# A change to a kernel

A Trainium2 kernel in raw Bass. Each change is traced through the code before it is run; then its result is given, and at the end why.

## The inputs

From the reference program:

~~~python
D_MODEL = 1024
BATCH = 1
SEQ = 512
DEPTH = 1
DEC_BATCH = 8
DEC_SEQ = 1
PAST_LEN = 2048
PAGE_SIZE = 128
F32 = jnp.float32
EPS = 1e-6
N_META = 16
N_BRANCH = 4
BRANCH_W = D_MODEL // N_BRANCH
HA = 4
DVA = BRANCH_W // HA
DQA = DVA // 2
QBLK = 128
HB = 4
DKB = BRANCH_W // HB
DVB = BRANCH_W // HB
RET_CHUNK = 128
ROPE_BASE = 10000.0
WC = BRANCH_W
HC = 4
BWC = WC // HC
CONV_W = 4
LRU_C = 8.0
HD = 4
DVD = BRANCH_W // HD
DKD = DVD // 2
GLA_RANK = 16
GLA_TAU = 16.0
GLA_CHUNK = 16
N_GROUPS = 4
EXP_PER_GROUP = 4
N_EXPERTS = N_GROUPS * EXP_PER_GROUP
TOP_K_IN = 2
D_EXPERT = 256
SPLITS = (HA * 2 * DQA, HA * 2 * DQA, HA * DVA,
          HB * DKB, HB * DKB, HB * DVB, HB * DVB,
          WC, WC,
          HD * DKD, HD * DKD, HD * DVD, HD * DVD, GLA_RANK)
IN_W = sum(SPLITS)
kernel_name = 'hybrid_diffattn_retention_rglru_gla_hmoe_step'
~~~

The reference program's inputs, by name, type and shape:

~~~text
x_prompt: float32 [1, 512, 1024]
x_sample: float32 [8, 1, 1024]
cache_k_a: float32 [1, 160, 128, 4, 64]
cache_v_a: float32 [1, 160, 128, 4, 64]
state_ret: float32 [1, 8, 4, 64, 64]
state_lru_h: float32 [1, 8, 256]
state_lru_conv: float32 [1, 8, 3, 256]
state_gla: float32 [1, 8, 4, 32, 64]
page_table: int32 [8, 16]
meta: float32 [16, 1024]
norm1: float32 [1, 1024]
w_in: float32 [1, 1024, 3088]
qn: float32 [1, 32]
kn: float32 [1, 32]
lam: float32 [1, 4, 32]
an: float32 [1, 64]
rn: float32 [1, 64]
conv_w: float32 [1, 4, 256]
conv_b: float32 [1, 256]
lru_wa: float32 [1, 4, 64, 64]
lru_ba: float32 [1, 256]
lru_wx: float32 [1, 4, 64, 64]
lru_bx: float32 [1, 256]
lru_lam: float32 [1, 256]
gla_w2: float32 [1, 16, 128]
gla_b: float32 [1, 128]
gn: float32 [1, 64]
w_branch: float32 [1, 4, 256, 1024]
w_merge: float32 [1, 1024, 4096]
b_merge: float32 [1, 4096]
w_out: float32 [1, 1024, 1024]
norm2: float32 [1, 1024]
rg_w: float32 [1, 1024, 4]
rg_b: float32 [1, 4]
re_w: float32 [1, 1024, 16]
re_b: float32 [1, 16]
ex_w1: float32 [1, 16, 1024, 256]
ex_w3: float32 [1, 16, 1024, 256]
ex_w2: float32 [1, 16, 256, 1024]
~~~

## The kernel

This version passes the check below. Parts that the changes do not touch are left out, as marked.

~~~python
from contextlib import ExitStack
import concourse.bass as bass
from concourse import mybir
F32 = mybir.dt.float32
I32 = mybir.dt.int32
ALU = mybir.AluOpType
ACT = mybir.ActivationFunctionType
X = mybir.AxisListType.X
P = 128
DM = 1024
KT = DM // P
META, SEQ, DEC = 16, 512, 8
L = META + SEQ
T = L + DEC
HT = T // 2
N = SEQ + DEC
HN = N // 2
NB = 5
# ... lines 19 to 23 left out
SLOTS = PAGES + 1
# ... lines 25 to 31 left out
RB = N // NB
WCH = 1280
RING = 6
# ... lines 35 to 37 left out
C_ID, C_PERM, C_B32, C_B64, C_ONE = 0, 128, 256, 384, 512
C_SEL = 640
C_COS = C_SEL + 159
C_SIN = C_COS + T
C_DT = C_SIN + T
# ... lines 43 to 46 left out
C_EPS = C_NEW + 1
C_LT = C_EPS + 1
C_IO = C_LT + P
C_W = C_IO + 16
V_N1, V_QN, V_KN, V_AN, V_RN, V_GN = 0, 16, 17, 18, 19, 20
V_CW, V_CB, V_BA, V_BX, V_LL, V_GB, V_BM, V_RB = 22, 30, 32, 34, 36, 38, 39, 71
V_LAM, V_ST = 91, 219
V_WA = V_ST + 64
V_WX = V_WA + 256
V_RW = V_WX + 256
V_DA = V_RW + 160
V_G2 = V_DA + 128
V_W = V_G2 + 128
PROJ = (["AQ0", "AQ1", "AK0", "AK1", "V0", "AMS0", "AMS1", "AMS2", "AMS3", "V1",
# ... lines 61 to 68 left out
CHUNKS = ["AQ0", "AQ1", "AK0", "AK1", "V0", "V1", "BQ0", "BQ1", "BK0", "BK1",
          "BG0", "BG1", "V2", "V3", "CX0", "CX1", "CG0", "CG1", "DQ", "DK", "DV0", "DV1", "DR0", "DR1"]
N_IN = len(CHUNKS)
MERGES = [f"G{n}{m}" for n in "BCAD" for m in range(KT)]
# ... lines 73 to 76 left out
GT = {name: i + 1 for i, name in enumerate(["v"] + list(range(16)) + ["k", "u", "so", "o0", "o1"])}
# ... lines 78 to 80 left out
CH = CHUNKS + MERGES + ["DP0", "DP1"] + [f"WO{m}" for m in range(KT)]
CAT = {name: i for i, name in enumerate(CH)}
def program(nc, w_in, w_mg, w_dp, w_out, w_13, w_2, x_d, n2_d, xT_d, const_d, vec_d, ret0_d, gla0_d, kc, vc, pt, o):
    with ExitStack() as ctx:
        def sb(name, cols, dt=F32):
            return ctx.enter_context(nc.sbuf_tensor(name, [P, cols], dt))
        def sem(name):
            return ctx.enter_context(nc.semaphore(name))
# ... lines 89 to 95 left out
        cst = sb("cst", C_W)
        vec = sb("vec", V_W)
        xn = sb("xn", KT * T)
        ring = sb("ring", RING * WCH)
        sgd = sb("sgd", KT * N)
        qk = sb("qk", 8 * T)
        bg, cg, dr = sb("bg", 2 * T), sb("cg", 2 * T), sb("dr", 2 * T)
        cx = sb("cx", 2 * (L + 3))
        dqk = sb("dqk", 2 * T + 16)
        dv = sb("dv", 2 * T)
        ea = sb("ea", 1024)
        vtok = sb("vtok", NB * 512)
        br = sb("br", 8 * N)
        kv = sb("kv", SLOTS * 256)
        tmp = sb("tmp", 4288)
        qb = sb("qb", 2144)
        sgt = sb("sgt", 2 * N)
        g0 = sb("g0", 512)
# ... lines 114 to 116 left out
        ps = ctx.enter_context(nc.psum_tensor("ps", [P, 8, 512], F32))
        def cc(at, n=1, rows=slice(0, P)):
            return cst[rows, at:at + n]
        def vv(at, n=1, rows=slice(0, P)):
            return vec[rows, at:at + n]
        def view(t, off, *dims):
            n = 1
            for d in dims:
                n *= d
            a = t[:, off:off + n]
            if len(dims) == 1:
                return a
            names = "abcd"[:len(dims)]
            return a.rearrange(f"p ({' '.join(names)}) -> p {' '.join(names)}", **dict(zip(names[1:], dims[1:])))
        ident = cc(C_ID, P)
# ... lines 132 to 134 left out
        acc = view(qk, 0, KT, N)
# ... lines 136 to 162 left out
        sc = small[:, 136:200]
# ... lines 164 to 168 left out
        W = view(cst, C_DT, DEC, SLOTS, 4)
        qk8 = sgt[0:DEC, 0:512]
        ones, eps0 = qb[:, 0:P], sc[:, 60:61]
        fold4 = sc[:, 56:60]
        dg = view(br, 4 * N, 2, T)
        la, cum = view(ea, 0, T), view(ea, META, SEQ)
        gS, gD = view(ea, 544, 4, 64), view(ea, 800, 4)
        kdm, es = view(ea, 816, META), view(ea, 832, DEC)
        lev = view(tmp, 0, 3, 2, SEQ)
        vtd, vtm = view(tmp, 6 * SEQ, 4, 256), vtok[0:META, 2048:2304]
        kdt, kdtm = view(qb, 2 * T, 4, P), vtok[0:META, 2304:2304 + P]
        vbs = view(qb, 2 * T + 512, 64, DEC)
        am = view(vtok, 0, H, 4, P)
# ... lines 182 to 191 stand in the diff
        tot = view(dr, 320, NB, NE)
# ... lines 193 to 199 stand in the diff
        yb = [view(ring, 4 * DM + DM * i, 2, 512) for i in range(2)]
# ... lines 201 to 208 stand in the diff
        ld_c, ld_v, ld_s = sem("ld_c"), sem("ld_v"), sem("ld_s")
        ld_rs, ld_q = sem("ld_rs"), sem("ld_q")
        x_sq = sem("x_sq")
        xms, xsd, xn_ok = sem("xms"), sem("xsd"), sem("xn_ok")
        pj, pj_free = sem("pj"), sem("pj_free")
# ... lines 214 to 223 left out
        mg, mg_used = sem("mg"), sem("mg_used")
# ... lines 225 to 228 left out
        s_mxt, s_mxm, s_tot = [(smp_t, i + 1) for i in range(3)]
        a_raw, a_osq, sr_ok, s_av = sem("a_raw"), sem("a_osq"), sem("sr_ok"), sem("s_av")
        la_z, s_dv = sem("la_z"), sem("s_dv")
        vb_ld, msk_ok = sem("vb_ld"), sem("msk_ok")
        gla_t, gla_v, g_exp, g_so_ev = sem("gla_t"), sem("gla_v"), sem("g_exp"), sem("g_so_ev")
# ... lines 234 to 241 stand in the diff
        m_xe, m_yst = [sem("m_xe0"), sem("m_xe1")], [sem("m_yst0"), sem("m_yst1")]
        m_t, m_tev, m_h1, m_si, m_h = sem("m_t"), sem("m_tev"), sem("m_h1"), sem("m_si"), sem("m_h")
        m_ht, m_htev, m_y, m_ya, m_yd = sem("m_ht"), sem("m_htev"), sem("m_y"), sem("m_ya"), sem("m_yd")
        o_go, o_ld, o_t, o_tev, o_h1 = sem("o_go"), sem("o_ld"), sem("o_t"), sem("o_tev"), sem("o_h1")
# ... lines 246 to 262 left out
        def fold(a, w):
            return a.rearrange("p (a b) -> p a b", a=2)
        POOL_OUTS = 2
        @block.sync
        def _(sp):
            def reader_done(c):
# ... lines 269 to 273 left out
                elif name.startswith("WO"):
                    sp.wait_ge(wo_rd[int(name[2])], 1)
                else:
                    sp.wait_ge(pj, AT[name] + 1)
            def chunk(c):
# ... lines 279 to 281 left out
                if name in CHUNKS:
                    src, n = w_in[c], 1024
                elif name in MERGES:
                    src, n = w_mg[c - N_IN], 1280
                elif name.startswith("DP"):
                    src, n = w_dp[int(name[2])], 1024
                else:
                    src, n = w_out[int(name[2])], 1024
                s = c % RING
                sp.dma_start(ring[:, s * WCH:s * WCH + n], src).then_inc(w_ld[s], 16)
            def cache(j):
                b, half, is_v = j % 16 // 2, j % 2, j // 16
# ... lines 294 to 298 left out
                src = vc if is_v else kc
                for g, page in enumerate(pages):
                    sp.dma_start(kvb[half][:, g, :], src[bass.ds(page, 1), :, :].rearrange("a p c -> (a p) c"))\
                      .then_inc(kv_ld[half], 16)
# ... lines 303 to 305 left out
            for i in range(4):
                two = slice(2 * i, 2 * i + 2)
                sp.dma_start(xraw[:, two, :], xT_d[:, two, :]).then_inc(ld_x[i], 16)
# ... lines 309 to 312 left out
            sp.dma_start(cst[:, :], const_d).then_inc(ld_c, 16)
# ... lines 314 to 316 left out
            sp.dma_start(g0[:, :], gla0_d).then_inc(ld_s, 16)
            def chunks_to(c, end):
                for i in range(c, end):
                    chunk(i)
                return end
# ... lines 322 to 329 left out
            sp.dma_start(qbc, scr_qk[:, 0:256].partition_broadcast(P)).then_inc(ld_q, 16)
# ... lines 331 to 340 left out
            c = chunks_to(c, CAT["GB0"] + RING)
# ... lines 342 to 345 left out
            for h in range(H):
                sp.dma_start(rv[64 * (h % 2):64 * (h % 2) + 64, h // 2, :, :],
                             scr_v[:, 256 + h * 64:256 + h * 64 + 64].partition_broadcast(64)).then_inc(ld_rs, 16)
            jk = 18
            for halves in HALVES:
                for _ in range(halves):
                    if jk < 32:
                        cache(jk)
                        jk += 1
# ... lines 355 to 363 stand in the diff
                sp.dma_start(w13b[w], w1).then_inc(m_w[w], 16)
                sp.dma_start(w2b[w], w2).then_inc(m_w[w], 16)
            def rows(i, s):
                src = scr_x[i * P:(i + 1) * P, :] if isinstance(i, int) else scr_x[bass.ds(i * P, P), :]
                sp.dma_start(xe[s], src).then_inc(m_xe[s], 16)
            sp.wait_ge(br_ok, 4)
            sp.wait_ge(rs_out, 16)
# ... lines 371 to 382 stand in the diff
                for w in range(DEEP):
                    sp.wait_ge(m_t, q * DEEP + (w - 2))
                    rows(q * DEEP + (w - 1), (w - 1) % 2)
                    sp.wait_ge(m_y, q * DEEP + (w - DEEP + 1))
                    expert(q * DEEP + w, w)
# ... lines 388 to 391 left out
            with sp.If(n_over > 0):
# ... lines 393 to 395 left out
                with sp.Fori(0, n_over) as i:
                    sp.wait_ge(o_go, i + 1)
                    e = sp.value_load(itab[0:1, bass.ds(i + 10, 1)], min_val=0, max_val=NE - 1)
                    sp.dma_start(w13b[0], w_13[bass.ds(e, 1), :, :, :].rearrange("a p k n -> (a p) k n")).then_inc(o_ld, 16)
                    sp.dma_start(w2b[0], w_2[bass.ds(e, 1), :, :, :].rearrange("a p k n -> (a p) k n")).then_inc(o_ld, 16)
                    sp.dma_start(xe[0], scr_x[bass.ds(i * P + NE * P, P), :]).then_inc(o_ld, 16)
            for b in range(NB):
                sp.wait_ge(y_ok, b + 1)
                sp.dma_start(o["y"][b * RB:(b + 1) * RB, :], hres[b]).then_inc(y_out, 16)
            sp.wait_ge(y_out, 16 * NB)
        @block.tensor
        def _(pe):
            def loaded(c):
                pe.wait_ge(w_ld[c % RING], 16 * (c // RING + 1))
# ... lines 410 to 412 left out
            def free(t):
                if t == 4:
                    pe.wait_ge(pj_free, 2)
                elif t >= 3:
                    pe.wait_ge(pj_free, t - 1)
# ... lines 418 to 486 left out
            def transposes(s):
# ... lines 488 to 493 left out
                for b in range(i + 2):
                    rows = P if b <= i else META
                    bk, c0 = wt_at(b)
# ... lines 497 to 630 left out
            def sample_values(j):
                b, half = j // 2, j % 2
                ns = HALF + half
                pe.wait_ge(kv_ld[half], (128, 144)[half] * (DEC + b + 1))
                if half == 0 and b >= 2:
                    pe.wait_ge(sr_ok, b - 1)
                for s in range(ns):
                    g = 32 * (s % 4)
                    mm = pe.matmul(ps[g:g + H, 4 + b % 2, 0:256], W[:, b, half * HALF + s, :], kvb[half][:, s, :],
                                   start=(half == 0 and s < 4), stop=(half == 1 and s >= ns - 4),
                                   tile_position=(0, g))
# ... lines 642 to 649 left out
            def gla_values():
# ... lines 651 to 655 left out
                mm.then_inc(gla_t, 1)
            def gla_pairs(r):
# ... lines 658 to 662 left out
                if l >= 0:
                    pe.wait_ge(gla_v, GV[f"qk{l // 3}"])
# ... lines 665 to 673 left out
                mm.then_inc(gla_t, 1)
            def gla_keys():
# ... lines 676 to 681 left out
                pe.transpose(ps[0:META, 7, 256:256 + P], kdm, ident).then_inc(gla_t, 1)
            def gla_states():
# ... lines 684 to 689 left out
                mm.then_inc(gla_t, 1)
# ... lines 691 to 697 left out
                mm.then_inc(gla_t, 1)
            def gla_out():
                pe.wait_ge(gla_v, GV["s"])
                pe.wait_ge(g_so_ev, 1)
                for a in range(2):
# ... lines 703 to 711 left out
                    mm.then_inc(gla_t, 1)
# ... lines 713 to 751 left out
            for m in range(KT):
                if m == 4:
                    pe.wait_ge(d_sq, 2)
                    stat("DOS", cc(C_B32, P), [osq[:, t, :] for t in range(2)], HN)
                gate_tile("D", m)
# ... lines 757 to 796 stand in the diff
            pe.matmul(ps[:, 5, 0:NB * NE], cst[0:RB, C_ONE:C_ONE + P], selm, start=True, stop=True).then_inc(rank_ok, 1)
            def rows_T(s):
                for k in range(KT):
                    mm = pe.transpose(ps[:, k // 4, (k % 4) * P:(k % 4 + 1) * P], xe[s][:, k * P:(k + 1) * P], ident)
                return mm
            def hidden(s, w):
                for k in range(KT):
                    mm = pe.matmul(ps[:, 2 + s, :], xeT[s][:, k, :], w13b[w][:, k, :], start=(k == 0), stop=(k == KT - 1))
                return mm
            def hidden_T(s):
                for f in range(2):
                    mm = pe.transpose(ps[:, 4 + s, f * P:(f + 1) * P], hm[s][:, f * P:(f + 1) * P], ident)
# ... lines 809 to 828 left out
                    end(i, w)
            def end(i, w):
                pe.wait_ge(m_htev, i)
                if not (isinstance(i, int) and i < 2):
                    pe.wait_ge(m_ya, i - 1)
                    pe.wait_ge(m_yd, i - 1)
                outputs((w - 1) % 2, (w - 1) % DEEP).then_inc(m_y, 1)
            pe.wait_ge(m_xe[0], 16)
            rows_T(0).then_inc(m_t, 1)
            for w in range(DEEP):
                step(0, w)
            with pe.Fori(1, NE // DEEP - 1) as q:
                for w in range(DEEP):
                    step(q, w)
# ... lines 843 to 862 left out
        def _(act):
            link = Chain(act, ach)
            act.dma_start(vec[:, 0:V_BM], vec_d[:, 0:V_BM]).then_inc(ld_n, 16)
            act.dma_start(vec[:, V_BM:V_W], vec_d[:, V_BM:V_W]).then_inc(ld_v, 16)
            for k in range(KT):
# ... lines 868 to 870 left out
                act.activation(xsq[:, k % 4, :], xraw[:, k, :], ACT.Square).then_inc(x_sq, 1)
            act.wait_ge(init_ok, 1)
            act.wait_ge(xms, KT)
            act.activation(fold(rstd, HT), bank2(2, HT), ACT.Sqrt, bias=eps0, scale=1.0 / DM).then_inc(xsd, 1)
            act.wait_ge(ld_n, 16)
            act.wait_ge(ld_v, 16)
            act.activation(xxs[:, :, :, 0:3], view(vec, V_ST, 2, DEC, 3), ACT.Copy).then_inc(c_st, 1)
            act.wait_ge(par, 1)
            act.activation(sc[:, 3:5], sc[:, 1:3], ACT.Exp).then_inc(lam_e, 1)
            link(act.activation(sc[:, 24:26], vv(V_LL, 2), ACT.Abs))
            act.activation(sc[:, 26:28], sc[:, 24:26], ACT.Exp, scale=-1.0).then_inc(lam_e, 1)
            act.wait_ge(ld_c, 16)
            eps = cc(C_EPS)
# ... lines 884 to 889 left out
            def copy(name, dst, w, func=ACT.Copy, **kw):
                act.activation(fold(dst, w), pair(name, w), func, **kw).then_inc(pj_free, 1)
            def spread(name, dst, off=0, scale=1.0, smp=None):
# ... lines 893 to 895 left out
                act.activation(smp, ps[:, b + 1, L - HT:HT], ACT.Copy, scale=scale).then_inc(pj_free, 1)
            def exps(s):
# ... lines 898 to 901 left out
                for m in range(2):
                    act.wait_ge(smx, 2 * s + (2 if i == 3 else m + 1))
                    nb = sc[:, 8 + 2 * (s % 2) + m:9 + 2 * (s % 2) + m]
                    ins = act.activation(prb[:, s % 2, m, 0:min(n, 512)], ps[:, 4 + m, 0:min(n, 512)], ACT.Exp, bias=nb,
                                         accum_out=sc[:, 12 + 2 * (s % 2) + m:13 + 2 * (s % 2) + m])
                    if i == 3:
                        c0 = 256 + META * m
                        ins = act.activation(prb[:, s % 2, m, 512:n], ps[:, 7, c0:c0 + META], ACT.Exp, bias=nb,
                                             accum_out=sc[:, 36 + m:37 + m])
                    ins.then_inc(sexp, 1)
            def wt_copy(s):
# ... lines 913 to 918 left out
                src = ps[0:META, 7, 0:P] if i == 3 else ps[0:META, 6, P * (i + 1):P * (i + 2)]
                act.activation(wtb[0:META, s % 2, i + 1, :], src, ACT.Copy).then_inc(swt_ev, 1)
            for name in PROJ[:AT["LA"] + 1]:
                t = AT[name]
                kind, i = name[:-1], (int(name[-1]) if name[-1].isdigit() else 0)
                if kind in ("AQ", "AK"):
                    j = 2 * (kind == "AK") + i
                    act.wait_ge(pj_free, t + 1)
                    act.wait_ge(xn_ok, KT)
                    act.activation(asq[:, j, :], aqk[:, j, :], ACT.Square).then_inc(a_sq, 1)
                elif kind == "V":
                    b = ready(name)
                    act.activation(vt[:, 0:4, i * P:(i + 1) * P], ps[:, b, :].rearrange("p (a c) -> p a c", c=P), ACT.Copy)
                    act.activation(vt[0:T - 4 * P, 4, i * P:(i + 1) * P], ps[0:T - 4 * P, b + 1, 0:P], ACT.Copy)\
                       .then_inc(pj_free, 1)
                    if i == 3:
                        act.wait_ge(pj_free, t + 1)
# ... lines 936 to 961 left out
                elif kind == "DV":
                    copy(name, dvv[:, i, :], HT)
                    if i == 1:
                        act.wait_ge(pj_free, t + 1)
# ... lines 966 to 968 left out
                elif name == "DA":
                    b = ready(name)
                    act.wait_ge(s_qk, 16)
                    act.activation(fold(das, HT), ps[0:16, b:b + 2, 0:HT], ACT.Copy).then_inc(pj_free, 1)
                elif name == "LA":
                    act.activation(fold(dg[:, 0, :], HT), pair(name, HT), ACT.Identity, bias=vv(V_GB)).then_inc(pj_free, 1)
                    act.wait_ge(pj_free, t + 1)
                    link(act.activation(dg[:, 1, :], dg[:, 0, :], ACT.Abs))
                    link(act.activation(dg[:, 1, :], dg[:, 1, :], ACT.Exp, scale=-1.0))
                    act.activation(dg[:, 1, :], dg[:, 1, :], ACT.Ln, bias=cc(C_ONE)).then_inc(la_z, 1)
# ... lines 979 to 983 left out
            for t in range(2):
                act.wait_ge(at_o, 2 * NB * (t + 1))
                act.activation(brv[:, 2 + t, 0:SEQ], ps[:, 6 + t, :], ACT.Copy).then_inc(ob_ev, 1)
            act.wait_ge(st_mm, 1)
            act.activation(rst, ps[0:64, 7, 0:256].rearrange("p (h v) -> p h v", h=H), ACT.Copy).then_inc(st_ev, 1)
# ... lines 989 to 993 left out
            for t in range(2):
                act.wait_ge(b_cen, t + 1)
                act.activation(bn[:, t, :], brv[:, 2 + t, :], ACT.Square).then_inc(b_sq, 1)
# ... lines 997 to 999 left out
            act.activation(S[:, :, :, :], S[:, :, :, :], ACT.Exp).then_inc(s_exp, 1)
# ... lines 1001 to 1005 left out
            act.wait_ge(pj_free, AT["CI1"] + 1)
            for t in range(2):
                act.activation(aa[:, t, :], rr[:, t, :], ACT.Exp, scale=sc[:, 20 + t:21 + t])
                act.activation(th[:, t, :], rr[:, t, :], ACT.Tanh, scale=sc[:, 20 + t:21 + t]).then_inc(c_act, 1)
            act.wait_ge(c_q, 1)
            act.activation(rr[:, :, :], th[:, :, :], ACT.Sqrt, scale=-1.0).then_inc(c_act, 1)
            def merge(n, m, i):
                if i >= 2:
                    act.wait_ge(mg_used, i - 1)
# ... lines 1015 to 1024 left out
            def projection(n, m, i):
                copy(f"P{n}{m}", ptv[:, i % 2, :], HN)
                act.wait_ge(pj_free, AT[f"P{n}{m}"] + 1)
# ... lines 1028 to 1038 left out
            def gla_samples():
                act.wait_ge(gla_t, GT["so"])
                act.activation(brv[:, 6:8, SEQ:N], ps[:, 7, 0:2 * DEC].rearrange("p (a b) -> p a b", a=2), ACT.Copy)\
                   .then_inc(g_so_ev, 1)
            def gla_out(g):
                act.wait_ge(gla_t, GT[f"o{g}"])
                act.activation(brv[:, 6 + g, 0:SEQ], ps[:, 6 + g, :], ACT.Copy).then_inc(d_raw, 1)
            act.wait_ge(rst_out, 16)
            halves = 0
            for i, (n, m) in enumerate(ORDER):
                if (n, m) == ("C", 7):
# ... lines 1050 to 1056 left out
                    for t in range(2):
                        act.wait_ge(a_raw, 2)
                        act.activation(osq[:, t, :], brv[:, t, :], ACT.Square).then_inc(a_osq, 1)
                merge(n, m, i)
                for b in range(halves // 2, (halves + HALVES[i]) // 2):
                    act.wait_ge(v_used, 2 * b + 2)
                    act.activation(sgrp[:, b, :], ps[:, 4 + b % 2, 0:256], ACT.Copy).then_inc(sr_ok, 1)
# ... lines 1064 to 1073 left out
            for g in range(2):
                act.activation(osq[:, g, :], brv[:, 6 + g, :], ACT.Square).then_inc(d_sq, 1)
            act.wait_ge(*s_w)
            for m in range(KT):
                if m == 4:
                    copy("DOS", osd[:, 0, :], HN, ACT.Sqrt, bias=eps, scale=0.5)
                copy(f"GD{m}", sgv[:, m, :], HN, ACT.Sigmoid, bias=vv(V_BM + 24 + m))
            for m in range(KT):
                i = 3 * KT + m
                act.wait_ge(mg_used, i - 1)
                copy(f"PD{m}", ptv[:, i % 2, :], HN)
# ... lines 1085 to 1103 stand in the diff
                return act.activation(si[s], ps[:, 2 + s, 0:256], ACT.Silu)
            def out_copy(s):
                return act.activation(yb[s][:, 0, :], ps[:, 6, :], ACT.Copy)
            def step(q, s, last=False):
                i, o_ = q * 2 + s, 1 - s
# ... lines 1109 to 1145 left out
        def _(dve):
            link = Chain(dve, dch)
            tt, ts, stt = dve.tensor_tensor, dve.tensor_scalar, dve.scalar_tensor_tensor
# ... lines 1149 to 1151 left out
            for k in range(KT):
                dve.wait_ge(ld_x[k // 2], 16)
                ts(xgv[:, k, :], xraw[:, k, :], vv(V_N1 + k), None, ALU.mult).then_inc(xg_ok, 1)
            dve.wait_ge(xsd, 1)
            link(dve.reciprocal(rstd, rstd))
            def scaled(name):
                dve.wait_ge(pj, AT[name] + 1)
                b = EARLY[name]
                tt(fold(aqk[:, 2 * (name[1] == "K") + int(name[2]), :], HT), ps[:, b:b + 2, 0:HT], fold(rstd, HT), ALU.mult)\
                  .then_inc(pj_free, 1)
            scaled("AQ0")
            scaled("AQ1")
            for k in range(KT):
                if k == 4:
                    scaled("AK0")
                stt(xnv[:, k, :], xraw[:, k, :], vv(V_N1 + k), rstd, ALU.mult, ALU.mult).then_inc(xn_ok, 1)
# ... lines 1168 to 1172 left out
            dve.tensor_reduce(sc[:, 1:3], lp, X, ALU.add).then_inc(par, 1)
# ... lines 1174 to 1189 left out
            stt(sc[:, 20:22], q, -16.0, z, ALU.mult, ALU.add).then_inc(c_par, 1)
            for i in range(4):
                dve.wait_ge(pj_free, AT[f"AMS{i}"] + 1)
# ... lines 1193 to 1195 left out
            def causal_max(s):
                i = s % 4
                n = META + P * (i + 1)
                for m in range(2):
# ... lines 1200 to 1204 left out
                    if i < 3:
                        dve.tensor_reduce(nb, main[:, 0:k], X, ALU.max, negate=True).then_inc(smx, 1)
                    else:
# ... lines 1208 to 1211 left out
                        tt(nb, sc[:, 38:39], sc[:, 39:40], ALU.min).then_inc(smx, 1)
# ... lines 1213 to 1250 left out
            def sample_scores(j):
                b, half = j // 2, j % 2
# ... lines 1253 to 1305 left out
            ts(mxb, cst[0:64, C_ONE:C_ONE + P], mx1, None, ALU.mult).then_inc(s_mx1[0], 1)
            for t in range(2):
                dve.wait_ge(pj_free, AT[f"BMEAN{t}"] + 1)
# ... lines 1309 to 1311 left out
            tt(S, S, Mb.unsqueeze(2).to_broadcast([P, DEC, SLOTS, 8]), ALU.subtract).then_inc(s_sub[0], 1)
            for t in range(2):
                dve.wait_ge(pj_free, AT[f"BVAR{t}"] + 1)
# ... lines 1315 to 1323 left out
            stt(th[:, :, :], rr[:, :, :], 1.0, th[:, :, :], ALU.add, ALU.mult).then_inc(c_q, 1)
# ... lines 1325 to 1331 left out
            tt(brv[:, 4:6, :], th[:, :, META:T], cgv[:, :, META:T], ALU.mult).then_inc(br_ok, 1)
# ... lines 1333 to 1371 left out
            def pairs(r):
                l, hp = r // 2 - 1, r % 2
                dve.wait_ge(gla_t, GT[r])
# ... lines 1375 to 1378 left out
            def values():
                dve.wait_ge(gla_t, GT["v"])
                dve.tensor_copy(vtd.rearrange("p i c -> p (i c)"), ps[:, 6:8, :].rearrange("p a n -> p (a n)")).then_inc(gla_v, 1)
            def keys():
                dve.wait_ge(gla_t, GT["k"])
                dve.tensor_copy(kdt.rearrange("p i c -> p (i c)"), ps[:, 6, :])
                dve.tensor_copy(vtok[0:META, 2048:2304 + P], ps[0:META, 7, 0:256 + P]).then_inc(gla_v, 1)
# ... lines 1386 to 1391 left out
            def chain():
                dve.wait_ge(gla_t, GT["u"])
# ... lines 1394 to 1400 left out
            def a_norm():
                for t in range(2):
                    dve.wait_ge(pj_free, AT[f"AOS{t}"] + 1)
# ... lines 1404 to 1422 left out
            arguments(2)
            factors(2)
            for r in range(14, 16):
                pairs(r)
# ... lines 1427 to 1432 stand in the diff
            for g in range(2):
                link(stt(brv[:, 6 + g, :], brv[:, 6 + g, :], vv(V_GN + g), osd[:, 0, :], ALU.mult, ALU.mult))
                ins = tt(brv[:, 6 + g, :], brv[:, 6 + g, :], drv[:, g, META:T], ALU.mult)
            ins.then_inc(br_ok, 1)
            dve.wait_ge(mg_used, 3 * KT)
            for m in range(KT):
                i = 3 * KT + m
                dve.wait_ge(mg, i + 1)
# ... lines 1441 to 1476 stand in the diff
                link(tt(oh, eq, w4, ALU.mult))
                link(dve.tensor_reduce(c, oh, X, ALU.max))
                link(tt(oh, oh, c.to_broadcast([RB, NB, 4]), ALU.is_equal))
            gl, le = l_[:, :, 0:4], l_[:, :, 4:20].rearrange("p b (g e) -> p b g e", g=4)
            link(dve.tensor_reduce(one[2], gl, X, ALU.max))
# ... lines 1482 to 1488 stand in the diff
            for b in range(NB):
                ins = tt(ge[:, b, :, :], le[:, b, :, :], r[4][:, b, :].unsqueeze(2).to_broadcast([RB, 4, 4]), ALU.mult)
            link(ins)
            link(dve.tensor_reduce(r[7], ge.rearrange("p b g e -> p b e g"), X, ALU.add))
            link(dve.tensor_reduce(one[8], r[7], X, ALU.max))
            link(tt(r[9], r[7], one[8].to_broadcast([RB, NB, 4]), ALU.is_equal))
            first_of(r[10], r[9], one[5])
            link(stt(r[11], r[10], NEG, r[7], ALU.mult, ALU.add))
            link(dve.tensor_reduce(one[12], r[11], X, ALU.max))
# ... lines 1498 to 1504 stand in the diff
            link(tt(one[16], one[15], one[1], ALU.mult))
            for fx, oh in ((f1, r[10]), (f2, r[14])):
                for b in range(NB):
                    ins = tt(fx[R][:, b, :, :], oh[:, b, :].unsqueeze(1).to_broadcast([RB, 4, 4]),
                             r[4][:, b, :].unsqueeze(2).to_broadcast([RB, 4, 4]), ALU.mult)
                link(ins)
            fl = [v[R].rearrange("p b g e -> p b (g e)") for v in (f1, f2, sel, pos)]
            tt(fl[2], fl[0], fl[1], ALU.add).then_inc(sel_ok, 1)
            dve.wait_ge(rank_ok, 1)
            link(dve.tensor_copy(fl[3], ps[R, 4, 0:NB * NE].rearrange("p (b e) -> p b e", b=NB)))
# ... lines 1515 to 1582 left out
            for b in range(NB):
                dve.wait_ge(yg[b], 32)
                link(stt(hres[b], y1[b], one[15][:, b, :], hres[b], ALU.mult, ALU.add))
                stt(hres[b], y2[b], one[16][:, b, :], hres[b], ALU.mult, ALU.add).then_inc(y_ok, 1)
        @block.gpsimd
        def _(pool):
# ... lines 1589 to 1610 left out
            def merge(i, n, m):
# ... lines 1612 to 1614 left out
                if i < KT:
                    pool.tensor_tensor(acc[:, m, :], g, p_, ALU.mult).then_inc(mg_used, 1)
                else:
                    link(pool.tensor_tensor(p_, g, p_, ALU.mult))
                    pool.tensor_tensor(acc[:, m, :], acc[:, m, :], p_, ALU.add).then_inc(mg_used, 1)
# ... lines 1620 to 1623 left out
            for l, size in enumerate(LEVELS[:7]):
                n = 64 // size
                half = msk[:, l, :].rearrange("p (b u s) -> p b u s", u=2, s=size)[:, :, 1, :]
                link(pool.affine_select(half, cc(C_ONE, 64).rearrange("p (b s) -> p b s", s=size), [[-2 * size, n], [0, size]],
                                        ALU.is_ge, 0.0, base=0, channel_multiplier=1))
                ins = pool.affine_select(half, half, [[2 * size, n], [0, size]], ALU.is_ge, 0.0, base=size - 1,
# ... lines 1630 to 1632 left out
            for i, (n, m) in enumerate(ORDER):
                if i == 1:
                    pool.wait_ge(br_ok, 2)
                    pool.wait_ge(s_dv, 16)
                    for h in range(H):
                        pool.dma_start(vbs[32 * h:32 * h + 32, :, :],
                                       scr_dv[64 * h:64 * h + 64, :].partition_broadcast(32)).then_inc(vb_ld, 16)
# ... lines 1640 to 1647 stand in the diff
                    pool.indirect_dma_start(out=scr_x, out_offset=on_rows(itab[0:RB, at:at + 1]),
                                            in_=tk[b], in_offset=None).then_inc(xs_ok, 16)
            def store(q, s):
                i = q * 2 + s
                pool.wait_ge(m_ya, i + 1)
# ... lines 1653 to 1711 left out
def kernel(**inputs):
# ... lines 1713 to 1716 left out
    def cols(v):
# ... lines 1718 to 1722 left out
    aq, ak, av, bq, bk, bv, bg_, cx_, cg_, dq, dk, dv_, dr_, da = [w[:, i:j] for i, j in zip(cut[:-1], cut[1:])]
# ... lines 1724 to 1791 left out
~~~

## The check

Each version is built for the chip and then run in the instruction-level simulator with its race detector on. The run must end, and the outputs must be finite and agree with the reference within bounds. A version can fail by a data race, a semaphore race, a deadlock, NaN or inf, wrong values, a read of memory that it has not written, or a refusal by the build. The simulator fills memory that was never written with NaN and refuses most reads of bytes that still belong to an earlier tile.

## Change 1, to the kernel above

~~~diff
--- before.py
+++ after.py
@@ -182,10 +182,11 @@
         msk = view(cst, C_DT + 544, 7, P)
         g0v = view(g0, 0, 64, DEC)
         das = sgt[0:16, 0:T]
-        hres = [view(tmp, b * DM, DM)[0:RB] for b in range(4)] + [bg[0:RB, 0:DM]]
-        tk = [view(xn, b * DM, DM)[0:RB] for b in range(4)] + [cg[0:RB, 0:DM]]
-        tT = view(qk, 0, KT, N)
-        n2row = dqk[0:RB, 0:DM]
+        hTr, hgT, hsq = view(tmp, 0, KT, N), view(xn, 0, KT, N), view(cst, C_DT, 4, N)
+        rw32, ms32, fold32, n2c = view(g0, 0, KT, 32), view(g0, 256, 32), view(g0, 288, 32), view(g0, 320, KT)
+        lgT = view(ea, 500, N)
+        hres = [view(xn, b * DM, DM)[0:RB] for b in range(4)] + [bg[0:RB, 0:DM]]
+        tk = [t[0:RB, 0:DM] for t in (cg, sgt, dqk)] + [view(cst, C_DT + i * DM, DM)[0:RB] for i in range(2)]
         lg = view(ea, 0, NB, 20)
         rt = view(ea, 100, 20, NB, 4)
         f1, f2, sel, pos = [view(dr, 80 * i, NB, 4, 4) for i in range(4)]
@@ -193,7 +194,7 @@
         ecnt, eov, eend, edel = [view(dr, 400 + 16 * i, NE) for i in range(4)]
         ecmp = view(dr, 464, OVER, NE)
         pos_f, tab_f = view(dr, 600, 10), view(dr, 610, OVER + 1)
-        w13b = [view(t, 0, KT, 512) for t in (kv, br, qk, xn)]
+        w13b = [view(t, 0, KT, 512) for t in (kv, br, qk, tmp)]
         w2b = [view(sgd, 0, 2, DM), view(sgd, 2 * DM, 2, DM), view(qb, 0, 2, DM), view(vtok, 0, 2, DM)]
         xe = [view(ring, DM * i, DM) for i in range(2)]
         xeT = [view(ring, 2 * DM + DM * i, KT, P) for i in range(2)]
@@ -201,8 +202,8 @@
         si = [view(ring, 6 * DM + 256 * i, 256) for i in range(2)]
         hm = [view(ring, 6 * DM + 512 + 256 * i, 256) for i in range(2)]
         hT = [view(cx, 256 * i, 2, P) for i in range(2)]
-        y1 = [view(kv, b * DM, DM)[0:RB] for b in range(4)] + [view(xn, 0, DM)[0:RB]]
-        y2 = [view(br, b * DM, DM)[0:RB] for b in range(4)] + [view(xn, DM, DM)[0:RB]]
+        y1 = [view(kv, b * DM, DM)[0:RB] for b in range(4)] + [view(tmp, 0, DM)[0:RB]]
+        y2 = [view(br, b * DM, DM)[0:RB] for b in range(4)] + [view(tmp, DM, DM)[0:RB]]
         w_ld = [sem(f"w_ld{i}") for i in range(RING)]
         ld_x, init_ok = [sem(f"ld_xt{i}") for i in range(4)], sem("init_ok")
         ld_n, xg_ok = sem("ld_n"), sem("xg_ok")
@@ -234,8 +235,9 @@
         d_raw, d_sq = sem("d_raw"), sem("d_sq")
         wo, wo_free, ld_x2 = sem("wo"), sem("wo_free"), sem("ld_x2")
         wo_rd = [sem("wo_rd0"), sem("wo_rd1")]
-        y_out, n2_sd, t_ok = sem("y_out"), sem("n2_sd"), sem("t_ok")
-        tt_t, tt_a, tt_d, lgm = sem("tt_t"), sem("tt_a"), sem("tt_d"), sem("lgm")
+        y_out, hsq_ok, hg_ok = sem("y_out"), sem("hsq_ok"), sem("hg_ok")
+        tt_t, tt_a, lgm = sem("tt_t"), sem("tt_a"), sem("lgm")
+        rw_ok, lg_t, lg_a, lg_d = sem("rw_ok"), sem("lg_t"), sem("lg_a"), sem("lg_d")
         r1, r2, sel_ok, rank_ok, idx_ok = sem("r1"), sem("r2"), sem("sel_ok"), sem("rank_ok"), sem("idx_ok")
         zeroed, xs_ok = sem("zeroed"), sem("xs_ok")
         m_w = [sem(f"m_w{i}") for i in range(DEEP)]
@@ -355,9 +357,8 @@
                 c = chunks_to(c, c + 1)
             chunks_to(c, len(CH))
             sp.wait_ge(gla_t, GT["o1"])
-            for b in range(NB):
-                sp.dma_start(hres[b], x_d[b * RB:(b + 1) * RB, :]).then_inc(ld_x2, 16)
-            sp.dma_start(n2row, n2_d.partition_broadcast(RB).rearrange("p a n -> p (a n)")).then_inc(ld_x2, 16)
+            sp.dma_start(hTr, xT_d[:, :, META:T]).then_inc(ld_x2, 16)
+            sp.dma_start(n2c, n2_d.rearrange("a (k p) -> p (a k)", p=P)).then_inc(ld_x2, 16)
             def expert(i, w):
                 w1, w2 = (w_13[i], w_2[i]) if isinstance(i, int) else \
                     [m[bass.ds(i, 1), :, :, :].rearrange("a p k n -> (a p) k n") for m in (w_13, w_2)]
@@ -371,12 +372,13 @@
             sp.wait_ge(mg_used, 4 * KT)
             expert(0, 0)
             expert(1, 1)
-            sp.wait_ge(lgm, 1)
+            sp.wait_ge(wo, KT)
             expert(2, 2)
+            sp.wait_ge(tt_t, 2 * NB)
+            expert(3, 3)
             sp.wait_ge(xs_ok, 16 * 2 * NB)
             rows(0, 0)
             rows(1, 1)
-            expert(3, 3)
             sp.wait_ge(m_t, 1)
             rows(2, 0)
             with sp.Fori(1, NE // DEEP) as q:
@@ -757,40 +759,60 @@
             pe.wait_ge(br_ok, 4)
             for m in range(KT):
                 branch_tile("D", m)
-            pe.wait_ge(mg_used, 4 * KT)
-            pe.wait_ge(pj_free, len(PROJ))
-            for c8 in range(8):
-                half, kp = c8 // 4, c8 % 4
-                c = CAT[f"WO{c8}"]
-                loaded(c)
-                for kk in range(2):
-                    k = 2 * kp + kk
-                    for b in range(NB):
-                        if k == 0 and half and b >= 3:
-                            pe.wait_ge(wo_free, b - 2)
-                        s0 = c % RING * WCH + kk * 512
-                        mm = pe.matmul(ps[0:RB, (half * NB + b) % 8, :], acc[:, k, b * RB:(b + 1) * RB],
-                                       ring[:, s0:s0 + 512], start=(k == 0), stop=(k == KT - 1))
-                        if k == KT - 1:
-                            mm.then_inc(wo, 1)
-                if c8 < len(CH) - RING - CAT["WO0"]:
-                    mm.then_inc(wo_rd[c8], 1)
-            def logits(b):
-                pe.wait_ge(tt_a, b + 1)
-                pe.wait_ge(tt_d, b + 1)
+            def out_tile(m):
+                t = len(PROJ) + m
+                if m < 2:
+                    pe.wait_ge(pj_free, t - 1)
+                else:
+                    pe.wait_ge(wo_free, m - 1)
                 for k in range(KT):
-                    mm = pe.matmul(ps[0:RB, 6, b * 32:b * 32 + 20], tT[:, k, b * RB:(b + 1) * RB],
-                                   vv(V_RW + 20 * k, 20), start=(k == 0), stop=(k == KT - 1))
-                return mm
+                    c8 = 4 * (m // 4) + k // 2
+                    c = CAT[f"WO{c8}"]
+                    if k % 2 == 0:
+                        loaded(c)
+                    if m == 0:
+                        pe.wait_ge(mg_used, 3 * KT + k + 1)
+                    s0 = c % RING * WCH + k % 2 * 512 + m % 4 * P
+                    for h in range(2):
+                        mm = pe.matmul(ps[:, 2 * (t % 2) + h, 0:HN], ring[:, s0:s0 + P], acc[:, k, h * HN:(h + 1) * HN],
+                                       start=(k == 0), stop=(k == KT - 1))
+                    if m == 3 and k in (1, 3):
+                        mm.then_inc(wo_rd[c8], 1)
+                mm.then_inc(wo, 1)
+            def logits(q):
+                pe.wait_ge(rw_ok, 1)
+                pe.wait_ge(hg_ok, 4 * q + 4)
+                pe.wait_ge(hsq_ok, 4 * q + 4)
+                for h in range(2):
+                    cols = slice(h * HN, (h + 1) * HN)
+                    for square in range(2):
+                        for j in range(4):
+                            w, v = (ms32, hsq[:, j, cols]) if square else (rw32[:, 4 * q + j, :], hgT[:, 4 * q + j, cols])
+                            mm = pe.matmul(ps[32 * j:32 * j + 32, 4 + h, 0:HN], w, v, start=(q == 0 and not square),
+                                           stop=(q == 1 and square == 1), tile_position=(0, 32 * j))
+                mm.then_inc(lg_t, 1)
+            def rows_of(src, b, n):
+                if n >= 3:
+                    pe.wait_ge(tt_a, n - 2)
+                bk = (0, 2, 6)[n % 3]
+                for k in range(KT):
+                    mm = pe.transpose(ps[0:RB, bk + k // 4, (k % 4) * P:(k % 4 + 1) * P], src[:, k, b * RB:(b + 1) * RB], ident)
+                mm.then_inc(tt_t, 1)
+            for m in range(KT):
+                out_tile(m)
+                if m == 4:
+                    logits(0)
+            logits(1)
+            rows_of(hgT, 0, 0)
+            pe.wait_ge(lg_a, 1)
+            pe.wait_ge(lg_d, 1)
             for b in range(NB):
-                pe.wait_ge(t_ok, b + 1)
-                for k in range(KT):
-                    mm = pe.transpose(ps[:, 2 + 2 * (b % 2) + k // 4, (k % 4) * P:(k % 4) * P + RB], tk[b][:, k * P:(k + 1) * P],
-                                      cst[0:RB, C_ID:C_ID + RB])
-                mm.then_inc(tt_t, 1)
-                if b:
-                    logits(b - 1)
-            logits(NB - 1).then_inc(lgm, 1)
+                mm = pe.matmul(ps[0:RB, 4, b * 32:(b + 1) * 32], lgT[:, b * RB:(b + 1) * RB], fold32, start=True, stop=True)
+            mm.then_inc(lgm, 1)
+            for b in range(1, NB):
+                rows_of(hgT, b, b)
+            for b in range(NB):
+                rows_of(hTr, b, NB + b)
             pe.wait_ge(sel_ok, 1)
             selm = sel[0:RB].rearrange("p b g e -> p (b g e)")
             pe.matmul(ps[0:RB, 4, 0:NB * NE], cst[0:RB, C_LT:C_LT + RB], selm, start=True, stop=True)
@@ -1085,19 +1107,32 @@
                 act.wait_ge(pj_free, AT[f"PD{m}"] + 1)
                 act.sem_inc(mg, 1)
             act.activation(sc[:, 54:55], eps, ACT.Sqrt)
+            for m in range(KT):
+                act.wait_ge(wo_free, m + 1)
+                if m >= 4:
+                    act.wait_ge(lg_t, 1)
+                act.activation(hsq[:, m % 4, :], hTr[:, m, :], ACT.Square).then_inc(hsq_ok, 1)
+            act.wait_ge(lg_t, 2)
+            act.activation(lgT[:, 0:HN], ps[:, 4, 0:HN], ACT.Copy).then_inc(lg_a, 1)
+            act.wait_ge(lgm, 1)
+            act.activation(sc[0:RB, 45:50], ps[0:RB, 4, 0:NB * 32].rearrange("p (b n) -> p b n", b=NB)[:, :, 20], ACT.Sqrt,
+                           bias=eps[0:RB, :]).then_inc(r2, 1)
+            def normed(b):
+                act.wait_ge(tt_t, b + 1)
+                bk = (0, 2, 6)[b % 3]
+                act.activation(fold(tk[b], 512), ps[0:RB, bk:bk + 2, :], ACT.Copy, scale=sc[0:RB, 40 + b:41 + b]).then_inc(tt_a, 1)
+            act.wait_ge(r1, 2)
+            act.activation(rt[0:RB, 0, :, :], rt[0:RB, 0, :, :], ACT.Exp).then_inc(r2, 1)
+            for b in range(2):
+                normed(b)
+            act.wait_ge(r1, 3)
+            act.activation(rt[0:RB, 1, :, 0:1], rt[0:RB, 1, :, 0:1], ACT.Exp).then_inc(r2, 1)
+            for b in range(2, NB):
+                normed(b)
             for b in range(NB):
-                act.wait_ge(wo_free, NB + b + 1)
-                link(act.activation(sgt[0:RB, 0:DM], hres[b], ACT.Square, accum_out=sc[0:RB, 40 + b:41 + b]))
-                act.activation(sc[0:RB, 45 + b:46 + b], sc[0:RB, 40 + b:41 + b], ACT.Sqrt, bias=eps[0:RB, :],
-                               scale=1.0 / DM).then_inc(n2_sd, 1)
-            for b in range(NB):
-                act.wait_ge(tt_t, b + 1)
-                act.activation(tT[:, 0:4, b * RB:(b + 1) * RB],
-                               ps[:, 2 + 2 * (b % 2), :].rearrange("p (k n) -> p k n", n=P)[:, :, 0:RB], ACT.Copy).then_inc(tt_a, 1)
-            act.wait_ge(r1, 1)
-            act.activation(rt[0:RB, 0, :, :], rt[0:RB, 0, :, :], ACT.Exp).then_inc(r2, 1)
-            act.wait_ge(r1, 2)
-            act.activation(rt[0:RB, 1, :, 0:1], rt[0:RB, 1, :, 0:1], ACT.Exp).then_inc(r2, 1)
+                act.wait_ge(tt_t, NB + b + 1)
+                bk = (0, 2, 6)[(NB + b) % 3]
+                act.activation(fold(hres[b], 512), ps[0:RB, bk:bk + 2, :], ACT.Copy).then_inc(tt_a, 1)
             def rows_copy(s):
                 return act.activation(xeT[s].rearrange("p (a k) n -> p a (k n)", a=2), ps[:, 0:2, :], ACT.Copy)
             def silu(s):
@@ -1427,6 +1462,7 @@
             keys()
             sample_states()
             chain()
+            dve.tensor_reduce(fold32, view(cst, C_ID, 4, 32).rearrange("p g r -> p r g"), X, ALU.add)
             a_norm()
             dve.wait_ge(pj_free, AT["DOS"] + 1)
             link(dve.reciprocal(osd[:, 0, :], osd[:, 0, :]))
@@ -1441,36 +1477,26 @@
                 p_ = ptv[:, i % 2, :]
                 link(tt(p_, sgv[:, m, :], p_, ALU.mult))
                 tt(acc[:, m, :], acc[:, m, :], p_, ALU.add).then_inc(mg_used, 1)
-            dve.wait_ge(ld_x2, 16 * (NB + 1))
-            def normalise(b):
-                dve.wait_ge(n2_sd, b + 1)
-                link(dve.reciprocal(sc[0:RB, 45 + b:46 + b], sc[0:RB, 45 + b:46 + b]))
-                stt(tk[b], hres[b], sc[0:RB, 45 + b:46 + b], n2row, ALU.mult, ALU.mult).then_inc(t_ok, 1)
-            for half in range(2):
-                for b in range(NB):
-                    dve.wait_ge(wo, half * NB + b + 1)
-                    hb = hres[b][:, half * 512:half * 512 + 512]
-                    tt(hb, hb, ps[0:RB, (half * NB + b) % 8, :], ALU.add).then_inc(wo_free, 1)
-                    if half and b >= 2:
-                        normalise(b - 2)
-            def rows_T_copy(b):
-                dve.wait_ge(tt_t, b + 1)
-                dve.tensor_copy(tT[:, 4:8, b * RB:(b + 1) * RB],
-                                ps[:, 3 + 2 * (b % 2), :].rearrange("p (k n) -> p k n", n=P)[:, :, 0:RB]).then_inc(tt_d, 1)
-            rows_T_copy(0)
-            normalise(NB - 2)
-            rows_T_copy(1)
-            normalise(NB - 1)
-            for b in range(2, NB):
-                rows_T_copy(b)
+            dve.wait_ge(ld_x2, 32)
+            for m in range(KT):
+                dve.wait_ge(wo, m + 1)
+                bk = 2 * ((len(PROJ) + m) % 2)
+                tt(fold(hTr[:, m, :], HN), fold(hTr[:, m, :], HN), ps[:, bk:bk + 2, 0:HN], ALU.add).then_inc(wo_free, 1)
+                dve.wait_ge(wo_free, m + 1)
+                ts(hgT[:, m, :], hTr[:, m, :], n2c[:, m:m + 1], None, ALU.mult).then_inc(hg_ok, 1)
+            dve.wait_ge(lg_t, 2)
+            dve.tensor_copy(lgT[:, HN:N], ps[:, 5, 0:HN]).then_inc(lg_d, 1)
             R = slice(0, RB)
             w4 = sc[R, 50:54]
             ts(w4, cst[R, C_IO:C_IO + 4], -1.0, 4.0, ALU.mult, ALU.add)
             w4 = w4.unsqueeze(1).to_broadcast([RB, NB, 4])
-            dve.wait_ge(lgm, 1)
-            l_ = lg[R, :, :]
-            link(tt(l_, ps[R, 6, 0:NB * 32].rearrange("p (b n) -> p b n", b=NB)[:, :, 0:20],
-                    vec[R, V_RB:V_RB + 20].unsqueeze(1).to_broadcast([RB, NB, 20]), ALU.add))
+            l_, rstd2 = lg[R, :, :], sc[R, 40:45]
+            dve.wait_ge(r2, 1)
+            dve.reciprocal(rstd2, sc[R, 45:50]).then_inc(r1, 1)
+            dve.wait_ge(r1, 1)
+            link(tt(l_, ps[R, 4, 0:NB * 32].rearrange("p (b n) -> p b n", b=NB)[:, :, 0:20],
+                    rstd2.unsqueeze(2).to_broadcast([RB, NB, 20]), ALU.mult))
+            link(tt(l_, l_, vec[R, V_RB:V_RB + 20].unsqueeze(1).to_broadcast([RB, NB, 20]), ALU.add))
             r = [rt[R, i, :, :] for i in range(20)]
             one = [rt[R, i, :, 0:1] for i in range(20)]
             def first_of(oh, eq, c):
@@ -1482,7 +1508,7 @@
             tt(r[0], gl, one[2].to_broadcast([RB, NB, 4]), ALU.subtract).then_inc(r1, 1)
             link(tt(r[3], gl, one[2].to_broadcast([RB, NB, 4]), ALU.is_equal))
             first_of(r[4], r[3], one[5])
-            dve.wait_ge(r2, 1)
+            dve.wait_ge(r2, 2)
             link(dve.tensor_reduce(one[6], r[0], X, ALU.add))
             link(dve.reciprocal(one[6], one[6]))
             ge = f1[R]
@@ -1498,7 +1524,7 @@
             tt(one[1], one[12], one[8], ALU.subtract).then_inc(r1, 1)
             link(tt(r[13], r[11], one[12].to_broadcast([RB, NB, 4]), ALU.is_equal))
             first_of(r[14], r[13], one[5])
-            dve.wait_ge(r2, 2)
+            dve.wait_ge(r2, 3)
             link(ts(one[15], one[1], 1.0, None, ALU.add))
             link(dve.reciprocal(one[15], one[15]))
             link(tt(one[15], one[15], one[6], ALU.mult))
@@ -1640,8 +1666,12 @@
                 merge(i, n, m)
             pool.wait_ge(gla_v, GV["s"])
             pool.dma_start(o["gla"], gst).then_inc(outs, 16)
+            link(pool.memset(g0[:, 0:288], 0.0))
+            pool.memset(ms32[:, 20:21], 1.0 / DM)
+            pool.tensor_copy(rw32[:, :, 0:20], view(vec, V_RW, KT, 20)).then_inc(rw_ok, 1)
             pool.wait_ge(idx_ok, 1)
             pool.wait_ge(zeroed, 16 * (NE + 2 * OVER))
+            pool.wait_ge(tt_a, NB)
             for n in range(2):
                 for b in range(NB):
                     at = 5 * n + b
~~~

### Trace

1. The diff, hunk by hunk.
- Views: `hTr` in tmp, `hgT` in xn, `hsq` in cst from C_DT, `rw32`/`ms32`/`fold32`/`n2c` in g0, `lgT` in ea. `hres` moves to xn and bg; `tk` to cg, sgt, dqk and cst.
- `w13b[3]` goes from xn to tmp; `y1[4]` and `y2[4]` go to tmp.
- Semaphores: `n2_sd`, `t_ok`, `tt_d` go; `hsq_ok`, `hg_ok`, `rw_ok`, `lg_t`, `lg_a`, `lg_d` come.
- SP: `ld_x2` now counts two DMAs (hTr, n2c). expert(2) waits `wo`, expert(3) waits `tt_t`.
- PE: output projection by feature tile `out_tile(m)`, banks 0-3; logits in banks 4 and 5; row transposes in bank pairs 0, 2, 6.
- ACT: squares, `lgT`, square root of the mean, row copies. DVE: `fold32`, residual add, `hgT`, reciprocal, logits scaling.
- Pool: fills g0 and waits `tt_a` before the scatter.

2. Sizes. N=520, T=536, DM=1024. hTr and hgT need 8*520=4160 columns; tmp and xn both have 4288. sgt has 1040, cg 1072, dqk 1088, each at least 1024. g0 uses 0:256, 256:288, 288:320, 320:328 of 512. hsq takes 2080 columns from C_DT=1871; where C_EPS and C_LT begin is in lines left out, so this stays undecided.

3. Does the new weight slicing address the same weights? Formerly chunk c8 held k=2*(c8%4)+kk at `kk * 512`, with output half c8//4. Now c8 = 4*(m//4)+k//2 and the offset is `k % 2 * 512 + m % 4 * P`. For m=5, k=3: c8=5, offset 512+128, which is output features 640-767. That is feature tile 5, so the values are right, transposed.

4. Semaphore `wo_rd`. len(CH)-RING-CAT["WO0"] is 8-6=2, so WO0 and WO1 need an increment before WO6 and WO7 reuse their slots. The new line is `if m == 3 and k in (1, 3): mm.then_inc(wo_rd[c8], 1)`; k=1 gives c8=0, k=3 gives c8=1. The targets are right. The moment has changed: it is now the fourth out_tile, where formerly it was the end of c8=0 and c8=1, in the first half.

5. What must happen before out_tile(3)? Run PE by hand.
- m=0: `pe.wait_ge(pj_free, t - 1)`, `mg_used` to 32, chunks WO0-WO3 loaded. `wo` becomes 1.
- m=1: `wo` becomes 2.
- m=2: `pe.wait_ge(wo_free, m - 1)` needs wo_free >= 1.
- m=3: needs wo_free >= 2, and only then come the wo_rd increments.

6. Who raises `wo_free`? Only DVE, in `tt(fold(hTr[:, m, :], HN), ... ALU.add).then_inc(wo_free, 1)`. Ahead of that loop stands `dve.wait_ge(ld_x2, 32)`. So the first wo_free needs both hTr and n2c to have landed.

7. Who raises `ld_x2`? The two `sp.dma_start(...)` lines for hTr and n2c, each adding 16, total 32. The count matches. Where are they on the SP stream? After `chunks_to(c, len(CH))` and `sp.wait_ge(gla_t, GT["o1"])`.

8. Does `chunks_to(c, len(CH))` need wo_rd? It issues every chunk up to WO7. Ring slot is c % 6, so WO6 overwrites WO0 and WO7 overwrites WO1. `reader_done` has `elif name.startswith("WO"): sp.wait_ge(wo_rd[int(name[2])], 1)`. The call inside `chunk` is in lines left out, but this branch with two semaphores exists for exactly these two reuses, and PE increments exactly two.

9. Closing the loop:
- SP at WO6 waits wo_rd[0] >= 1.
- wo_rd[0] comes from PE in out_tile(3).
- PE is held in out_tile(2) on wo_free >= 1.
- DVE is held before its first add on ld_x2 >= 32.
- ld_x2 needs the two DMAs that SP issues after WO6 and WO7.
Each wait sits ahead of the needed instruction on its own in-order stream. Could another engine break it? The only printed increments of ld_x2 are these two SP lines, and the only ones of wo_free and wo_rd are those quoted. The Trainium skill's page on debugging hangs names an unsatisfiable set of semaphore waits as a usual cause; this is one.

10. Did the old order have this cycle? Formerly wo_rd[0] and wo_rd[1] rose during half 0, where no wait on wo_free stood (`if k == 0 and half and b >= 3`). PE reached them without DVE, so SP finished the chunks and then loaded the residual. The removed loop confirms that the new dependency is the added `wo_free` wait at m=2 together with the increment at m=3.

11. Remaining places. Logits: each of the four column tiles opens its own quadrant with start on its first rw32 matmul, and ms32 accumulates into column 20, so groups do not clear each other; the Trainium skill's PSUM page gives clearing per bank and written quadrants. hsq has four slots; ACT waits `lg_t` 1 before m=4, which protects reuse.

12. Row reuse: hres overwrites xn only after tt_t >= 6, when every hgT transpose has completed, since matmuls complete in program order. `expert(3, 3)` waits tt_t 10, after the last hTr read. fold32 sums four 32-wide identity blocks, which folds the four groups. `r1` runs 1, 2, 3 and `r2` 1, 2, 3 with matching waits. Whether gst shares g0, which Pool clears right after the DMA, is in lines left out.

13. Weighing. The undecided spots (the end of the C_DT region, gst) are only possible faults. The cycle of step 9 holds on every schedule, and it is met before any router work. The forecast is that the kernel stops for ever with SP at WO6, PE at out_tile(2) and DVE at ld_x2.

Verdict before the run: it deadlocks (chance of passing: 4 in 100).

### Result

The version was refused by the build.

~~~text
ValueError: Your last dimension for in_n2 ap.ap=[[1, 128], [128, 8]] isn't contiguous! This results in O(n) DMAs for 1 element each. Fix or silence with `dma_start(..., allow_slow_non_contiguous=True)` or `with nc.allow_non_contiguous_dma(reason=...)`, which add [1, 1] padding
  line 1806, in kernel: program(nc, *args, o)
  line 268, in program: @block.sync
  line 361, in _: sp.dma_start(n2c, n2_d.rearrange("a (k p) -> p (a k)", p=P)).then_inc(ld_x2, 16)
~~~

## Trying a fix

The build refuses SP's n2c load. `n2_d.rearrange("a (k p) -> p (a k)", p=P)` gives source element k*128+p to partition p, so the source pattern in the message is [1, 128] then [128, 8]: its last dimension steps 128 elements and every run is one element. The change set this off by replacing the contiguous broadcast row with feature columns. A repair can load contiguous rows and still fill n2c. The full row, broadcast to 128 partitions of dqk, does so: DVE multiplies each block of 128 by the identity and sums it, leaving element k*128+p. dqk held n2row before and becomes tk[2] only later. The cycle of trace step 9 stands behind the refusal: both ld_x2 loads follow WO6, so they must move ahead of it, behind mg_used 32 to keep tmp's old protection.

~~~diff
--- before.py
+++ after.py
@@ -356,8 +356,10 @@
                         jk += 1
                 c = chunks_to(c, c + 1)
-            chunks_to(c, len(CH))
+            chunks_to(c, len(CH) - 2)
             sp.wait_ge(gla_t, GT["o1"])
+            sp.wait_ge(mg_used, 4 * KT)
             sp.dma_start(hTr, xT_d[:, :, META:T]).then_inc(ld_x2, 16)
-            sp.dma_start(n2c, n2_d.rearrange("a (k p) -> p (a k)", p=P)).then_inc(ld_x2, 16)
+            sp.dma_start(dqk[:, 0:DM], n2_d.partition_broadcast(P).rearrange("p a n -> p (a n)")).then_inc(ld_x2, 16)
+            chunks_to(len(CH) - 2, len(CH))
             def expert(i, w):
                 w1, w2 = (w_13[i], w_2[i]) if isinstance(i, int) else \
@@ -1479,4 +1481,7 @@
                 tt(acc[:, m, :], acc[:, m, :], p_, ALU.add).then_inc(mg_used, 1)
             dve.wait_ge(ld_x2, 32)
+            n2d = view(dqk, 0, KT, P)
+            link(tt(n2d, n2d, ident.unsqueeze(1).to_broadcast([P, KT, P]), ALU.mult))
+            link(dve.tensor_reduce(n2c, n2d, X, ALU.add))
             for m in range(KT):
                 dve.wait_ge(wo, m + 1)
~~~

The broadcast source has a contiguous last dimension, and the masked sum adds only zeros to one weight. ld_x2 still totals 32. SP now loads both before WO6, so DVE can raise wo_free and PE can reach out_tile(3). The mg_used wait needs only merges that precede DVE's ld_x2 wait. Risks remain in left-out lines: whether gst lies in g0, where C_EPS stands against hsq, and other users of the reused tiles. These keep the odds near even. Chance of passing: 50 in 100.

The patched version failed with a data race.

~~~text
PsumBankConflict: PSUM bank conflict (core 0): PE WRITE(ps) and the earlier Activation READ(ps) both use PSUM bank 0, partitions 0-31, and nothing orders them: the earlier instruction is Activation instruction #271 and engine PE is only synchronized with Activation instructions through #268. Two engines may not access one 2048-byte PSUM bank within the same 32-partition quadrant at the same time, reads included and whether or not their bytes overlap (here partitions 0-103 on Activation and 0-127 on PE): the bank is one single-ported RAM per partition and the hardware does not arbitrate. On trn2 the NEFF runs to completion and NRT reports TRAINIUM_NC_ERROR_TYPE_PSUM_COLLISION (NRT_EXEC_COMPLETED_WITH_ERR, code 1004), a colliding read can return corrupted data and a colliding Activation or DVE write is mostly dropped; measured for every pairing of a PE write, an Activation read or write and a DVE read or write in one block, clean across quadrants and across banks. Order the two with a semaphore wait, or put them on different banks. (neuron-cc's scheduler fences such pairs, in a pass co
~~~

### A second try, on top of the first

The first fault is gone: the build accepts the loads, the run passes the old cycle, and another fault that they hid now shows. The message, cut at its end, names a PE write to bank 0, partitions 0-127, against Activation's read #271 on 0-103, with PE ordered only through #268. The change's row copies use base banks (0, 2, 6) by n % 3. rows_of with n=9 waits tt_a 7, so PE knows only the copy of n=6, while copies 7, 8 and 9 read banks 2-3, 6-7 and 0-1. They fit #269 to #271. PE's next 128-partition write to bank 0 is `rows_T(0)`, behind only m_xe[0], which no hres copy precedes. hidden and the expert outputs likely meet the other two pairs. PE must wait for all 2 * NB copies, and one wait before rows_T(0) covers every bank.

~~~diff
--- before.py
+++ after.py
@@ -859,4 +859,5 @@
                 outputs((w - 1) % 2, (w - 1) % DEEP).then_inc(m_y, 1)
             pe.wait_ge(m_xe[0], 16)
+            pe.wait_ge(tt_a, 2 * NB)
             rows_T(0).then_inc(m_t, 1)
             for w in range(DEEP):
~~~

ACT raises tt_a five times in normed and five times for hres, ten in all, and those copies need only tt_t and the earlier router counts, all given before PE reaches the new wait. So no cycle arises, and PE's expert writes come after every row copy. What remains is a later fault in the expert loop, the overflow part or the reused tiles, whose lines are partly left out. Chance of passing: 77 in 100.

The patched version passed the check.

The check confirms the whole patch; no hunk ran alone, and nothing ran on a chip. It cures both faults, giving up the n2c load straight into columns and overlap before rows_T(0). The earlier `mg_used` wait is not shown to be needed. "which no hres copy precedes" is false: SP's `tt_t` 10 wait follows PE's `tt_a` 7 wait, so the copies of n=5 and 6 precede m_xe[0]; those of n=7 to 9 need not. The message, as printed, names no source line, so that the write is `rows_T(0)` is read from the code.

## Why change 1 failed

The rule behind the refusal comes from the message: in this raw Bass kernel, a DMA whose last dimension is not contiguous needs an explicit permission. The Trainium skill's DMA page gives the cost behind it, one descriptor per element. The removed load read whole rows through `partition_broadcast(RB)`.

The second fault falls under the Trainium skill's PSUM page: two engines must be kept apart by bank and quadrant, reads included. Before the change, Activation's last PSUM reads ahead of the experts filled `tT`. PE waited for them through `tt_a` before each `logits(b)`, so they were ordered before `rows_T(0)`. The new copies of hres have no later PE reader, and PE waits only for those whose banks `rows_of` uses again, so for the copies of n=7 to 9 that protection went.

On a chip. The build refuses this version, so no program exists and nothing reaches a chip.

The trace in hindsight. Step 1 noted that "`ld_x2` now counts two DMAs (hTr, n2c)", and step 7 checked only their count and their place on the queue. No step looked at the access pattern of the new operand, although the printed line shows it.

The build refusal came before the cycle of step 9 could run. The first patch moved the two loads ahead of WO6, and its run got as far as the bank conflict. That fits the reading, but the deadlock itself was never run. Step 13's "holds on every schedule" could only apply to a program that builds, so its forecast that the kernel stops for ever, and the verdict drawn from it, were wrong for this version. Step 10's "PE reached them without DVE" is too strong: the old PE first waited for `mg_used` at `4 * KT`, whose last increments DVE makes. What it did not need was DVE's residual add.

Steps 11 and 12 checked the logits and the reuse of SBUF, but did not follow the PSUM banks of the row copies into the expert part.

To carry over. When a change adds a DMA or alters its access pattern, write out the [step, count] pairs and check that the last dimension is contiguous, or that the code gives the explicit permission. When it adds PSUM accesses, follow each bank and quadrant to the next access by another engine, past the end of the changed part, and look for the wait that orders the two.
